# A change to a kernel

A Trainium2 kernel in raw Bass. Each change is traced through the code before it is run; then its result is given, and at the end why.

## The inputs

From the reference program:

~~~python
D_MODEL = 1024
BATCH = 1
SEQ = 1024
DEPTH = 2
DEC_BATCH = 8
DEC_SEQ = 8
PAST_LEN = 1024
PAGE_SIZE = 128
HEAD_DIM = 64
BLK = 128
DILATED = ((128, 1), (512, 4), (2048, 16))
N_DIL = len(DILATED)
H_A = D_MODEL // (2 * HEAD_DIM)
D_A = H_A * HEAD_DIM
QKV_A = N_DIL * 3 * D_A
D_B = D_MODEL // 2
GROUP_CH = 16
G_B = D_B // GROUP_CH
N_STATE = 64
H_C = D_MODEL // HEAD_DIM
KV_C = H_C // 4
WIN_C = 128
D_FF = 4 * D_MODEL
D_PLE = 256
N_AB = (DEPTH + 1) // 2
N_C = DEPTH // 2
RMS_EPS = 1e-6
NEG_INF = -1e30
kernel_name = 'hybrid_dilated_s5_sinkswa_decoder_step'
~~~

The reference program's inputs, by name, type and shape:

~~~text
x_prompt: float32 [1, 1024, 1024]
x_sample: float32 [8, 8, 1024]
cache_a1_kv: float32 [1, 8, 2, 128, 8, 64]
cache_a2_kv: float32 [1, 8, 2, 512, 8, 64]
cache_a3_kv: float32 [1, 8, 2, 1024, 8, 64]
state_b_re: float32 [1, 8, 32, 64]
state_b_im: float32 [1, 8, 32, 64]
cache_c_kv: float32 [1, 8, 2, 128, 4, 64]
p_prompt: float32 [2, 1, 1024, 256]
p_sample: float32 [2, 8, 8, 256]
w_in_ab: float32 [1, 1024, 5120]
w_out_ab: float32 [1, 1024, 1024]
ssm_a_re: float32 [1, 32, 64]
ssm_a_im: float32 [1, 32, 64]
ssm_log_dt: float32 [1, 32]
ssm_b_re: float32 [1, 32, 64, 16]
ssm_b_im: float32 [1, 32, 64, 16]
ssm_c_re: float32 [1, 32, 16, 64]
ssm_c_im: float32 [1, 32, 16, 64]
ssm_d: float32 [1, 512]
w_glu: float32 [1, 512, 512]
b_glu: float32 [1, 512]
w_in_c: float32 [1, 1024, 1536]
sinks_c: float32 [1, 16]
w_out_c: float32 [1, 1024, 1024]
g_pre_mix: float32 [2, 1024]
g_post_mix: float32 [2, 1024]
g_pre_ffn: float32 [2, 1024]
g_post_ffn: float32 [2, 1024]
g_ple: float32 [2, 1024]
w_ff1: float32 [2, 1024, 4096]
w_ff2: float32 [2, 4096, 1024]
w_ple: float32 [2, 256, 1024]
w_ple_gate: float32 [2, 1024, 1024]
~~~

## The kernel

This version passes the check below. Parts that the changes do not touch are left out, as marked.

~~~python
from contextlib import ExitStack, contextmanager
import concourse.bass as bass
from concourse import mybir
from concourse.alu_op_type import AluOpType as ALU
F32 = mybir.dt.float32
F32R = mybir.dt.float32r
ACT = mybir.ActivationFunctionType
AX = mybir.AxisListType.X
P = 128
D_MODEL = 1024
KC = D_MODEL // P
HEAD_DIM = 64
N_STATE = 64
H_A = 8
H_C = 16
NB, NS = 8, 8
SAMPLE = NB * NS
# ... lines 18 to 23 left out
SEEN = (128, 512, 512)
# ... lines 25 to 35 left out
W_U, W_QKV, W_GLU, W_OUT = 0, 2, 20, (21, 69)
W_FF, W_PLE, W_GATE = (25, 73), (57, 105), (59, 107)
W_QC, W_KC, W_VC, N_SLOTS = 63, 67, 68, 111
# ... lines 39 to 42 left out
UNITS = ([4] * 2 + ([4] * 2 + [2] * 4) * 3 + [4] + [2] * 4 + [2] + [2, 8] * 15 + [8] + [0, 8] + [2] * 4
         + [2] * 5 + [4] + [2] * 4 + [2] + [2, 8] * 15 + [8] + [0, 8] + [2] * 4)
assert len(UNITS) == N_SLOTS
UNITS_AT = [sum(UNITS[:s]) for s in range(N_SLOTS + 1)]
# ... lines 47 to 50 left out
def buffer_of(slot):
    return (slot - sum(w <= slot for w in W_PLE)) % 2
class Count:
    def __init__(self, sem):
        self.sem, self.base, self.extra = sem, 0, 0
    @property
    def at(self):
        return self.base + self.extra
    def add(self, n=1):
        self.extra += n
        return self.at
@contextmanager
def turns(eng, n, per):
    start = {c: c.at for c in per}
    with eng.Fori(0, n) as i:
        for c, k in per.items():
            c.base, c.extra = start[c] + i * k, 0
        yield i
    for c, k in per.items():
        assert c.extra == k, (c.sem, c.extra, k)
        c.base, c.extra = start[c] + n * k, 0
def build(nc, a):
# ... lines 73 to 84 left out
    with ExitStack() as ctx:
        def region(name, cols, *stages):
            made = []
            for stage in stages:
                with ExitStack() as s:
                    for n, c, dt in stage:
                        made.append(s.enter_context(nc.sbuf_tensor(n, [P, c], dt)))
                    assert sum(c for _, c, _ in stage) <= cols, (name, stage)
# ... lines 93 to 96 left out
        def sem(name):
            return ctx.enter_context(nc.semaphore(name))
# ... lines 99 to 146 left out
            [("hv", 2 * ST * S5_COLS, F32), ("ut", 32 * (N_BLK + NB), F32), ("rx", 4 * 1024, F32), ("ys", 512, F32),
             ("ubs", L_BLK * 512, F32)],
            [("e5", 12 * T, F32), ("zb", 4 * T, F32)])
        kt_sb = (kt_sb0, kt_sb1)
        psum = ctx.enter_context(nc.psum_tensor("psum", [P, 8, 512], F32))
        raw_in, hi_made, split, slot_done = sem("raw_in"), sem("hi_made"), sem("split"), sem("slot_done")
        full, free = sem("full"), (sem("free0"), sem("free1"))
        const_in = sem("const_in")
        x_half, x_in, x_out, x_made = sem("x_half"), sem("x_in"), sem("x_out"), sem("x_made")
        sq_made, sq_used, sums_read, inv_made = sem("sq_made"), sem("sq_used"), sem("sums_read"), sem("inv_made")
        tail_mm, tail_sq, tail_out, sig_made, kc_used, rst_mm = (
            sem(n) for n in ("tail_mm", "tail_sq", "tail_out", "sig_made", "kc_used", "rst_mm"))
# ... lines 159 to 164 stand in the diff
        ss_max, vec_arg = sem("ss_max"), sem("vec_arg")
        out_done, kept, v_out, v_turned = sem("out_done"), sem("kept"), sem("v_out"), sem("v_turned")
        sx_in, kv_used, mask_in = sem("sx_in"), sem("kv_used"), sem("mask_in")
        k_in, v_in = (sem("k_in0"), sem("k_in1")), (sem("v_in0"), sem("v_in1"))
        qb_made, ss_mm, ss_masked, ss_exp, ss_norm = (sem(n) for n in ("qb_made", "ss_mm", "ss_masked", "ss_exp", "ss_norm"))
        st_mm, st_taken, spv_mm, spv_taken = (sem(n) for n in ("st_mm", "st_taken", "spv_mm", "spv_taken"))
        ssm_in, vec_act, u_out, ca_made, bt_made, bt_mm, b_evict, k_mm, k_evict, k_made, t_made, ca_parked, b_parked, k_parked, t_parked = (
            sem(n) for n in ("ssm_in", "vec_act", "u_out", "ca_made", "bt_made", "bt_mm", "b_evict", "k_mm", "k_evict",
                             "k_made", "t_made", "ca_parked", "b_parked", "k_parked", "t_parked"))
        kz_in, ub_in, bm_in, ubs_in, t_in, h0_in, d_in, ca_in, ys_out, ys_in = (
            sem(n) for n in ("kz_in", "ub_in", "bm_in", "ubs_in", "t_in", "h0_in", "d_in", "ca_in", "ys_out", "ys_in"))
        ut_mm, ut_act, ut_dve, v_mm, v_taken, ys_mm, ys_taken, hp_made, y_mm, y_taken, turn_mm, state_out = (
            sem(n) for n in ("ut_mm", "ut_act", "ut_dve", "v_mm", "v_taken", "ys_mm", "ys_taken", "hp_made", "y_mm",
                             "y_taken", "turn_mm", "state_out"))
        w_dif, w_exp, comb_made, so_made, mix_back, mix_high, mix_low = (
            sem(n) for n in ("w_dif", "w_exp", "comb_made", "so_made", "mix_back", "mix_high", "mix_low"))
        mix_out = (sem("mix_out0"), sem("mix_out1"))
        og_loaded = (sem("og_loaded0"), sem("og_loaded1"))
        def tiles(t, n):
            return t[:, :].rearrange("p (n c) -> p n c", n=n)
        XA, XD, TMP = tiles(xa, KC), tiles(xd, KC), tiles(tmp, 2)
# ... lines 186 to 204 left out
        QST, QCST = tiles(q_st, 8), tiles(qc_st, 16)
# ... lines 206 to 208 left out
        def prompt_cols(g, i):
            if g == 0:
                return lambda x: x[:, :, bass.ds(SAMPLE + i * P, P)]
            if g == 1:
                return lambda x: x[:, :, bass.ds(SAMPLE + i[1] * 512 + i[0], P, 4)]
            return lambda x: x[:, :, bass.ds(SAMPLE + i, P, 8)]
        def key_cols(g, i, nk):
            if nk == 1:
                return prompt_cols(g, i)
# ... lines 218 to 222 left out
        def over_tiles(eng, g, per_tile, tile):
            if g == 1:
                def pair(i, first, last):
                    tile((i, 0), 1, None if first else ((i - 1, 1), 2), ((i, 1), 2))
# ... lines 227 to 231 left out
            else:
# ... lines 233 to 236 left out
                first = 2 - g // 2
                with turns(eng, 7 - first, per_tile) as i:
                    tile(i + first, nk, (i + (first - 1), nk), (i + (first + 1), nk))
                tile(7, nk, (6, nk), None)
        class Units:
            def __init__(self):
                self.full, self.done, self.free = Count(full), Count(slot_done), (Count(free[0]), Count(free[1]))
            def wait(self, eng, last):
                c = self.done if last else self.full
                eng.wait_ge(c.sem, c.add())
# ... lines 247 to 255 left out
            def per(self, *slots):
# ... lines 257 to 262 left out
        N_A_STEPS, N_C_STEPS = 3 * 8 * 4, 8 * 8
        @block.sync
        def _(sp):
            spl, stored, units = Count(split), Count(out_done), Units()
            made, oout, keeps = Count(o_made), Count(o_out), Count(kept)
            xin, xout, xm = Count(x_in), Count(x_out), Count(x_made)
            fed = [0]
            def feed(slot, first=False):
                if not first:
                    sp.wait_ge(split, spl.add())
                src = a["wall"][bass.ds(slot, 1), :, :].rearrange("a p n -> p (a n)")
                sp.dma_start(w_raw[:, :], src).then_inc(raw_in, 16)
            def feed_to(end):
                n = end - fed[0]
                if not fed[0]:
                    feed(0, first=True)
# ... lines 279 to 289 left out
            sp.dma_start(XA[:, 0:4, :], a["xT"][:, 0:4, :]).then_inc(x_half, 16)
            sp.dma_start(XA[:, 4:8, :], a["xT"][:, 4:8, :]).then_inc(x_in, 16)
# ... lines 292 to 323 left out
            for g in range(3):
                first = W_QKV + 6 * g
                feed_to(first + 4)
# ... lines 327 to 334 left out
                feed_to(first + 5)
# ... lines 336 to 344 left out
                if g == 0:
                    sp.wait_ge(ca_made, 1)
                    sp.dma_start(s5_ca, ca_e[:, :]).then_inc(ca_parked, 16)
                    feed_to(first + 6)
# ... lines 349 to 352 left out
                    feed_to(first + 7)
# ... lines 354 to 356 left out
                feed_to(first + 8)
                units.all_free(sp)
                store(a["okp"][g], XA[:, 4:8, PADS - w:PADS])
                store(a["oks_new"][g], XA[:, 4:8, 0:SAMPLE])
                sp.dma_start(qk_keep[:, g, :, :], XA[:, :, 0:SAMPLE]).then_inc(kept, 16)
                keeps.add(32)
                feed_to(first + 9)
                def tile(i, nk, before, after, g=g):
                    sp.wait_ge(o_made, made.add())
# ... lines 366 to 369 left out
                    elif g == 1:
# ... lines 371 to 379 left out
                else:
                    for t in range(8):
# ... lines 382 to 384 left out
                        elif t == 4:
# ... lines 386 to 390 left out
            sp.wait_ge(pv_mm, N_A_STEPS)
# ... lines 392 to 395 left out
            used, smm, masked = Count(kv_used), Count(ss_mm), Count(ss_masked)
# ... lines 397 to 456 left out
            for layer in range(2):
# ... lines 458 to 468 left out
                sp.dma_start(x_keep, XA).then_inc(x_out, 16)
# ... lines 470 to 495 left out
                if layer == 0:
                    feed_to(W_GATE[0] + 6)
                    sp.wait_ge(x_in, xin.at)
                    for m in range(KC):
                        sp.wait_ge(x_made, xm.add())
                        sp.dma_start(x_keep[:, m, :], XA[:, m, :]).then_inc(x_out, 16)
                        xout.add(16)
                    feed_to(W_VC + 4)
                    sp.wait_ge(slot_done, W_VC + 1)
                    sp.wait_ge(free[0], UNITS_AT[W_VC + 1] // 2)
                    sp.wait_ge(free[1], UNITS_AT[W_VC + 1] // 2)
# ... lines 507 to 510 left out
                    sp.wait_ge(o_made, made.add(8))
# ... lines 512 to 515 left out
                else:
                    feed_to(N_SLOTS)
                    for m in range(KC):
                        sp.wait_ge(x_made, xm.add())
                        store(a["yT"][:, m, :], XA[:, m, :])
            sp.wait_ge(out_done, stored.at)
            sp.wait_ge(x_out, xout.at)
            sp.wait_ge(o_out, oout.at)
            sp.wait_ge(kept, keeps.at)
        @block.gpsimd
        def _(pool):
            def split_slot(slot, high, low):
                pool.wait_ge(raw_in, 16 * (slot + 1))
# ... lines 529 to 535 stand in the diff
                    continue
                if slot >= 2:
                    earlier = slot - 2 - any(slot - 2 <= w < slot for w in W_PLE)
                    pool.wait_ge(slot_done, earlier + 1)
                for layer in range(2):
                    if slot == W_FF[layer] + 1:
                        pool.wait_ge(lo_made, LO_MIXED[layer] + 16)
                    elif slot == W_GATE[layer]:
                        pool.wait_ge(whole_sum, (5, 14)[layer])
                    elif slot == W_GATE[layer] + 1:
                        pool.wait_ge(lo_made, LO_MIXED[layer] + 24 + 2 * FF_BLOCKS + 24)
                split_slot(slot, w_hi[buffer_of(slot)], w_lo[buffer_of(slot)])
        @block.tensor
# ... lines 549 to 556 stand in the diff
            def whole_sums():
                pe.wait_ge(part_added, added.add(8))
                pe.wait_ge(free[0], u.free[0].at)
                for c in range(3):
                    mm = pe.matmul(UNIT[0][:, c, :], mean[:, :], rs[:, c * CH:(c + 1) * CH], start=True, stop=True)
                mm.then_inc(whole_sum, 1)
                pe.wait_ge(sums_read, rms.add())
            def halves(slot, kcs):
                return [t[buffer_of(slot)][:, 0:2048].rearrange("p (k c) -> p k c", k=kcs) for t in (w_hi, w_lo)]
            def slot_ready():
                pe.wait_ge(split, spl.add())
            def mean_square(c, tail):
                cols = slice(c * CH, c * CH + CH)
# ... lines 570 to 580 left out
            def part_of_unit(slot, m, kc, c, XH, XL):
                WH, WL = halves(slot, KC)
# ... lines 583 to 592 left out
            def mixed_tail(slot):
                slot_ready()
                both_units_free()
                for c in range(3):
                    for m in range(2):
                        for kc in range(KC):
                            mm = part_of_unit(slot, m, kc, c, HH, HL)
                        if c == 2:
                            mm.then_inc(slot_done if m else full, 1)
                        elif m:
# ... lines 603 to 605 left out
            def arrive(slot, XH, XL, tail):
                slot_ready()
                both_units_free()
                for c in range(3):
                    pe.wait_ge(sums_read, rms.at + 2 + c)
                    for kc in range(KC):
# ... lines 612 to 615 left out
                        for m in range(2):
                            mm = part_of_unit(slot, m, kc, c, XH, XL)
# ... lines 618 to 622 left out
            def features(slot, XH, XL, kcs=KC, n_units=2, done=1, arriving=False, after={}, kcs_used=False):
                WH, WL = halves(slot, kcs)
                for m in range(n_units):
                    cols = slice(m * P, m * P + P)
                    s = m % 2
                    late(free[s], u.free[s].at)
                    u.free[s].add()
                    for kc in range(kcs):
                        if arriving and m == 0:
                            pe.wait_ge(lo_made, lo.add())
                        for w, x in ((WH, XH), (WL, XH), (WH, XL)):
                            first, last = kc == 0 and w is WH and x is XH, kc == kcs - 1 and x is XL
                            for c in range(3):
                                mm = pe.matmul(UNIT[s][:, c, :], w[:, kc, cols], x[:, kc, c * CH:(c + 1) * CH],
                                               start=first, stop=last)
# ... lines 638 to 645 left out
                    if m in after:
                        after[m]()
            def values(slot, XT=HH, XT_LO=HL, arriving=False):
                WH, WL = halves(slot, KC)
                for n, tt in enumerate(((0, 1, 2), (3, 4, 5), (6, 7), (8,))):
# ... lines 651 to 653 left out
                    tokens = [(lambda x: x[:, :, 0:P]) if t == 8 else prompt_cols(0, t) for t in tt]
                    def part_of(c, kc):
                        XH, XL = tokens[c](XT), tokens[c](XT_LO)
# ... lines 657 to 675 left out
            def slot_pairs(n, first, XH, XL, arriving=False):
                if arriving:
                    for k in range(2):
                        slot_ready()
                        features(first + k, XH, XL, arriving=k == 0)
                    n -= 1
                with turns(pe, n, {spl: 2, **u.per(2, 2)}):
                    for k in range(2):
                        slot_ready()
                        features(first + k, XH, XL)
            def attend(g, heads, keys, vals):
                steps, per_kv = heads // 2, 1 if heads == H_A else 4
                staged = QST if heads == H_A else QCST
# ... lines 689 to 695 stand in the diff
                            h = 2 * k + hh
                            kt = h // 2 if per_kv == 1 else h // 8
                            mm = pe.matmul(psum[:, k % 2, hh * 256:hh * 256 + nk * P], staged[:, h, :], K[:, kt],
                                           start=True, stop=True)
                        mm.then_inc(s_mm, 1)
                    def turn(k, nk):
                        pe.wait_ge(exp_made, n_exp.add())
                        m = n_ptt.add()
                        late(pt_taken, m - 2)
                        for hh in range(2):
                            for kb in range(nk):
                                o = (k % 2) * 512 + hh * 256 + kb * P
                                mm = pe.transpose(psum[:, 2 + k % 2, hh * 256 + kb * P:hh * 256 + kb * P + P],
                                                  pr[:, o:o + P], ident[:, :])
                        mm.then_inc(pt_mm, 1)
                    def weigh(k, i, nk):
                        if k == 0:
                            late(o_made, n_o.add() - 1)
                        pe.wait_ge(pt_taken, n_pv.add())
                        for hh in range(2):
                            h = 2 * k + hh
                            c = (h // per_kv) * HEAD_DIM
                            for kb in range(nk):
                                t = value_tile(g, i) - (nk - 1 - kb)
                                o = (k % 2) * 512 + hh * 256 + kb * P
                                mm = pe.matmul(psum[:, 4 + h // 8, (h % 8) * HEAD_DIM:(h % 8 + 1) * HEAD_DIM],
                                               pt[:, o:o + P], vals[:, bass.ds(t, 1), c:c + HEAD_DIM],
                                               start=kb == 0, stop=kb == nk - 1)
                        mm.then_inc(pv_mm, 1)
                    def outputs_turned():
                        pe.wait_ge(o_made, n_o.at)
# ... lines 727 to 732 left out
                    for k in range(steps):
# ... lines 734 to 736 left out
                        elif before:
                            turn(steps - 2 + k, before[1])
                        if k >= 3:
                            if k == 3 and before and heads == H_C:
                                outputs_turned()
                            weigh(k - 3, i, nk)
                        elif before:
                            weigh(steps - 3 + k, *before)
                    if not after:
                        turn(steps - 2, nk)
                        weigh(steps - 3, i, nk)
                        turn(steps - 1, nk)
                        weigh(steps - 2, i, nk)
# ... lines 750 to 758 stand in the diff
            whole_sums()
            for k in range(2):
                slot_ready()
                values(W_U + k, arriving=k == 0)
            for g in range(3):
                for k in range(2):
                    slot_ready()
                    values(W_QKV + 6 * g + k)
                if g == 0:
                    pe.wait_ge(ca_made, 1)
                    pe.wait_ge(bt_made, 1)
# ... lines 770 to 777 left out
                    for r in range(4):
                        if r:
                            pe.wait_ge(k_evict, 2 * r)
                        for k in range(4):
                            for c in range(2):
                                for h in range(2):
                                    rows = slice(64 * h, 64 * h + 64)
                                    mm = pe.matmul(psum[0:16, 6 + h, k * P:k * P + P], BB[rows, c, 4 * r + k, :],
                                                   CAE[rows, c, 4 * r + k, 0:8, :], start=c == 0, stop=c == 1)
                        mm.then_inc(k_mm, 1)
                slot_pairs(2, W_QKV + 6 * g + 2, HH, HL)
# ... lines 789 to 791 left out
                attend(g, H_A, XA[:, 4:8, :], V)
            pe.wait_ge(sx_in, 48)
            pe.wait_ge(o_made, n_o.at)
            KSN, VSN = tiles(ks_new, 12), tiles(vs_new, 3)
            QB, PT = qb[:, :].rearrange("p (g b c) -> p g b c", g=3, b=2), tiles(sp_t, 12)
            qbm, kin, vin, ssm_, sse, stt_, spt_ = Count(qb_made), [Count(s) for s in k_in], [Count(s) for s in v_in], Count(ss_masked), Count(ss_norm), Count(st_taken), Count(spv_taken)
            som = Count(so_made)
            def pair_scores():
# ... lines 800 to 802 left out
                late(ss_masked, ssm_.add() - 1)
# ... lines 804 to 807 left out
                for n in range(6):
                    g = n % 3
                    bank, first, width = (0, P + 64 * g, 64) if n < 3 else (g, 0, SEEN[g])
                    for b in range(2):
                        for j in range(4):
                            keys = KSN[:, 4 * g + j, :] if n < 3 else KK[g][b][:, j, :]
                            mm = pe.matmul(psum[32 * j:32 * j + 32, bank, first:first + width], QB[:, g, b, 32 * j:32 * j + 32], keys,
# ... lines 815 to 828 left out
            def pair_outputs():
                pe.wait_ge(spv_taken, spt_.add() - 1)
                for b in range(2):
                    pe.wait_ge(v_in[b], vin[b].add(208))
                    vb = tiles((va, v_sb)[b], 9)
                    for n in range(12):
                        rows = slice(0, 64 if n < 3 else P)
                        for j in range(4):
                            v = VSN[0:64, n, j * P:(j + 1) * P] if n < 3 else vb[:, n - 3, j * P:(j + 1) * P]
                            mm = pe.matmul(psum[32 * j:32 * j + 32, 6, b * P:b * P + P], PT[rows, n, 32 * j:32 * j + 32], v,
# ... lines 839 to 875 left out
            def block_outputs(r, bank, rows_out, cols, states):
                for k in range(4):
# ... lines 878 to 881 left out
                    for c in range(2):
                        for h in range(2):
                            rows = slice(64 * h, 64 * h + 64)
                            mm = pe.matmul(psum[0:rows_out, bank + h, k * P:k * P + P], states(c, j)[rows], CA[rows, c, j, 1:9, :],
# ... lines 886 to 890 left out
            for r in range(4):
# ... lines 892 to 895 left out
                block_outputs(r, 4 + 2 * (r % 2), NB, slice(N_BLK, N_BLK + NB), lambda c, j: H0[:, c, j, :]).then_inc(ys_mm, 1)
            for z in range(2):
# ... lines 898 to 901 left out
                for r in (2 * z, 2 * z + 1):
                    block_outputs(r, 2 * r, P, slice(0, N_BLK), lambda c, j: HV[:, c, j, 0:N_BLK]).then_inc(y_mm, 1)
# ... lines 904 to 926 left out
            features(W_GLU, ZH, ZL, kcs=4, n_units=4, after={k: lambda k=k: mixed_pair(k) for k in range(4)})
# ... lines 928 to 930 left out
            for layer in range(2):
                if layer == 1:
# ... lines 933 to 936 left out
                    features(W_QC, HL, HH, arriving=True, after={0: first_sums})
# ... lines 938 to 940 left out
                    for t in range(9):
                        first = 0 if t == 8 else SAMPLE + t * P
                        mm = pe.transpose(psum[:, 6, 8 * t:8 * t + 8], rs[0:8, first:first + P], ident[0:8, 0:8])
# ... lines 944 to 946 left out
                    features(W_KC, HL, HH)
                    slot_ready()
                    values(W_VC, HL, HH)
                    u.all_free(pe)
                    attend(0, H_C, KCT, VC)
# ... lines 952 to 984 left out
                def ff_up(slot):
                    slot_ready()
                    features(slot, HH, HL)
                    lo.add(2)
                def ff_down(slot, h):
                    slot_ready()
                    pe.wait_ge(lo_made, lo.at - (0 if slot == up + 31 else 2))
                    features(slot, HIDH[h], HIDL[h], kcs=2, n_units=8)
                arrive(up, HH, HL, True)
                lo.add(2)
                with turns(pe, 7, {spl: 4, lo: 4, **u.per(2, 8, 2, 8)}):
# ... lines 996 to 1008 left out
                features(W_PLE[layer] + 1, PH, PL, kcs=2, n_units=8, done=2,
                         after={1: two_chunks, 2: lambda: mean_square(2, False)})
# ... lines 1011 to 1017 left out
        def _(act):
            u, squ, lo, scl, tails, rd = Units(), Count(sq_used), Count(lo_made), Count(scaled), Count(tail_mm), Count(sums_read)
            xm, own = Count(x_made), Count(act_own)
            n_s, n_max, n_ptx, n_pt, n_pv, n_o, n_sc = (Count(s) for s in (s_mm, max_made, pt_mm, pt_mm, pv_mm, o_made, w_dif))
            n_turn, n_out = Count(turned), Count(o_out)
            def late(sem_, value):
                if not (isinstance(value, int) and value <= 0):
                    act.wait_ge(sem_, value)
# ... lines 1026 to 1028 left out
            def inverse_root(dst):
                act.wait_ge(sums_read, rd.at)
                act.activation(dst, dst, ACT.Exp, scale=-0.5).then_inc(inv_made, 1)
# ... lines 1032 to 1038 left out
            def part(kc, half, squares=TMP):
                late(part_added, parts.add() - 2)
                act.activation(squares[:, half, :], XA[:, kc, :], ACT.Square)\
                    .then_inc(part_made, 1)
            parts, wholes, squr = Count(part_added), Count(whole_sum), Count(sq_used)
            def high(dst, src, ready, n):
                act.wait_ge(ready, n)
                act.activation(dst, src, ACT.Copy).then_inc(hi_act, 1)
# ... lines 1047 to 1050 left out
            def take(dst, m, last, func=ACT.Copy, **kw):
                u.wait(act, last)
                act.activation(chunked(dst), UNIT[m % 2], func, **kw).then_inc(free[m % 2], 1)
                u.free[m % 2].add()
            def take_pairs(n, buf, first=0):
                with turns(act, n, u.per(2, 2)) as i:
                    for k in range(4):
                        take(buf[:, bass.ds(i * 4 + k + first, 1), :].rearrange("p a t -> p (a t)"), k, k % 2 == 1)
            def take_values(buf, cols):
                for n, (t, k) in enumerate(((0, 3), (3, 3), (6, 2), (8, 1))):
                    rows = slice(0, SAMPLE) if n == 3 else slice(0, P)
                    u.wait(act, n == 3)
                    s = n % 2
                    act.activation(buf[rows, t:t + k, cols], psum[rows, 3 * s:3 * s + k, 0:256], ACT.Copy).then_inc(free[s], 1)
# ... lines 1065 to 1079 stand in the diff
                            stage(i, k)
                    def exps(k):
                        act.wait_ge(max_made, n_max.add())
                        late(pt_mm, n_ptx.add() - 2)
                        for hh in range(2):
                            h = 2 * k + hh
                            o = (k % 2) * 512 + hh * 256
                            mm = act.activation(pr[:, o:o + nk * P], sm[:, o:o + nk * P], ACT.Exp, bias=stat[:, h:h + 1],
                                                accum_out=stat[:, 16 + h:17 + h])
                        mm.then_inc(exp_made, 1)
                    def turned_out(k, nk):
                        act.wait_ge(pt_mm, n_pt.add())
                        late(pv_mm, n_pv.add() - 2)
                        o = (k % 2) * 512
                        act.activation(pt[:, o:o + 512].rearrange("p (h c) -> p h c", h=2)[:, :, 0:nk * P],
                                       psum[:, 2 + k % 2, :].rearrange("p (h c) -> p h c", h=2)[:, :, 0:nk * P],
                                       ACT.Copy).then_inc(pt_taken, 1)
                    def outputs_high(i):
                        high(HH[:, :, bass.ds(i * P + SAMPLE, P)],
                             psum[:, 6:8, :].rearrange("p b (k c) -> p (b k) c", c=P), turned, n_turn.add())
                    for k in range(steps):
                        exps(k)
                        if k >= 2:
                            turned_out(k - 2, nk)
                        elif before:
                            turned_out(steps - 2 + k, before[1])
                        if k == 4 and before and heads == H_C:
                            outputs_high(before[0])
                        if k and after:
                            stage(after[0], k - 1)
                    if heads == H_C:
                        act.wait_ge(w_dif, n_sc.add())
                        act.activation(stat[:, 48:64], stat[:, 32:48], ACT.Exp).then_inc(w_exp, 1)
                    if after:
                        stage(after[0], steps - 1)
                    else:
                        turned_out(steps - 2, nk)
                        turned_out(steps - 1, nk)
                        if heads == H_C:
                            outputs_high(i)
                per = {n_s: steps, n_max: steps, n_ptx: steps, n_pt: steps, n_pv: steps}
                if heads == H_C:
                    per |= {n_sc: 1, n_turn: 1}
                over_tiles(act, g, per, tile)
            def vec(v):
                return sc[:, v * ST:(v + 1) * ST]
            act.wait_ge(ssm_in, 32)
            act.activation(vec(V_DT), vec(V_DT), ACT.Exp).then_inc(vec_act, 1)
            for kc in range(KC):
                act.wait_ge(*((x_half, 16) if kc < 4 else (x_in, 16)))
                part(kc, kc % 2)
            act.wait_ge(const_in, 64)
            act.wait_ge(whole_sum, wholes.add())
            log_of(chunked(rs[:, :]), UNIT[0])
            inverse_root(rs[:, :])
            norm_highs()
# ... lines 1136 to 1140 left out
            for k in range(1, 9):
                mm = act.activation(RP[:, :, k], vec(V_X), ACT.Exp, scale=float(k))
            mm.then_inc(vec_act, 1)
            for k in range(2):
                take_values(V, slice(256 * k, 256 * k + 256))
            act.wait_ge(lo_made, lo.at)
            for g in range(3):
# ... lines 1148 to 1152 left out
                for k in range(2):
                    take_values(V, slice(256 * k, 256 * k + 256))
                if g == 0:
                    for r in range(8):
                        act.wait_ge(bt_mm, r + 1)
                        act.activation(bm_e[:, 512 * r:512 * r + 512], psum[:, 6 + r % 2, :], ACT.Copy).then_inc(b_evict, 1)
                    act.wait_ge(b_parked, 16)
                    act.wait_ge(k_parked, 16)
                take_pairs(2, XA)
                u.all_free(act)
                if g == 0:
                    act.wait_ge(zeroed, 1)
                attend(g, H_A)
            smx, stm, kvu = Count(ss_max), Count(st_mm), Count(kv_used)
# ... lines 1167 to 1170 left out
            def pair_probs_turned():
                act.wait_ge(st_mm, stm.add())
                act.wait_ge(kv_used, kvu.at)
                act.activation(PT[0:64, 0:3, :], psum[0:64, 3, 0:384].rearrange("p (g c) -> p g c", g=3), ACT.Copy)
                act.activation(PT[:, 3:11, :], psum[:, 4:6, :].rearrange("p b (n c) -> p (b n) c", c=P), ACT.Copy)
                act.activation(PT[:, 11, :], psum[:, 3, 384:512], ACT.Copy).then_inc(st_taken, 1)
            pair_exp()
            for z in range(4):
# ... lines 1179 to 1182 left out
                act.activation(so[:, :], psum[:, 6, 0:256], ACT.Copy).then_inc(so_made, 1)
# ... lines 1184 to 1186 left out
            for r in range(0, 8, 2):
                act.wait_ge(ut_mm, r + 1)
                act.activation(UT[:, 4 * r:4 * r + 4, 0:N_BLK], psum[:, r % 4, :].rearrange("p (g b) -> p g b", g=4), ACT.Copy).then_inc(ut_act, 1)
            act.wait_ge(ut_mm, 9)
            act.activation(UT[:, :, N_BLK:], psum[:, 4, 0:32 * NB].rearrange("p (g b) -> p g b", g=32), ACT.Copy).then_inc(ut_act, 1)
            act.wait_ge(zeroed, 2)
            for i, (j0, n) in enumerate(V_CHUNKS):
                act.wait_ge(v_mm, i + 1)
                for c in range(2):
                    act.activation(HV[:, c, j0:j0 + n, 1:], psum[:, 2 * (i % 4) + c, 0:n * (N_BLK + NB)].rearrange("p (j b) -> p j b", j=n),
                                   ACT.Copy).then_inc(v_taken, 1)
            def groups(t, r, h):
                return t[:, :, r * P:(r + 1) * P].rearrange("p s (k h c) -> p h k s c", k=4, h=2)[:, h]
            for r in range(4):
                act.wait_ge(ys_mm, r + 1)
                for h in range(2):
                    act.activation(groups(UBS, r, h)[0:NB], psum[0:NB, 4 + 2 * (r % 2) + h, :].rearrange("p (k s c) -> p k s c", k=4, s=NS),
                                   ACT.Copy).then_inc(ys_taken, 1)
            for z in range(2):
                for r in (2 * z, 2 * z + 1):
                    act.wait_ge(y_mm, r + 1)
                    for h in range(2):
                        act.activation(groups(YT, r, h), psum[:, 2 * r + h, :].rearrange("p (k s c) -> p k s c", k=4, s=L_BLK),
                                       ACT.Copy).then_inc(y_taken, 1)
# ... lines 1211 to 1220 left out
            act.wait_ge(zeroed, 3)
# ... lines 1222 to 1227 left out
            for m in range(4):
# ... lines 1229 to 1233 left out
                for b in range(2):
                    act.wait_ge(turned, n_turn.add())
                    act.activation(HH[:, 0:4, SAMPLE + (2 * m + b) * P:SAMPLE + (2 * m + b + 1) * P],
                                   psum[:, 6 + b, :].rearrange("p (k c) -> p k c", c=P), ACT.Copy).then_inc(mix_high, 1)
            high(HH[:, 7, :], TMP[:, 1, :], scaled, scl.add())
            lo.add(4)
            for layer in range(2):
                if layer == 1:
                    act.wait_ge(rst_mm, 1)
                    act.activation(rst[:, :], psum[:, 6, 0:72].rearrange("p (t k) -> p t k", k=8)[:, :, 0], ACT.Copy).then_inc(act_own, 1)
                    act.wait_ge(act_own, own.add())
                    u.skip(2, 2, 2, 2, 2)
                    for n, tt in enumerate(((0, 1, 2), (3, 4, 5), (6, 7), (8,))):
                        rows = slice(0, SAMPLE) if n == 3 else slice(0, P)
                        u.wait(act, n == 3)
                        for c, t in enumerate(tt):
                            mm = act.activation(VC[rows, t, :], psum[rows, 3 * (n % 2) + c, 0:256], ACT.Copy, scale=rst[rows, t:t + 1])
# ... lines 1251 to 1253 left out
                    act.wait_ge(zeroed, 4)
                    attend(0, H_C)
# ... lines 1256 to 1264 left out
                    act.activation(PTC[:, 0:8, :], psum[:, 4:6, :].rearrange("p b (n c) -> p (b n) c", c=P), ACT.Copy)
                    act.activation(PTC[0:64, 8:16, :], psum[0:64, 6:8, :].rearrange("p b (n c) -> p (b n) c", c=P),
                                   ACT.Copy).then_inc(st_taken, 1)
# ... lines 1268 to 1270 left out
                for m in range(6):
                    take(XA[:, m, :], m, m % 2 == 1)
                    act.wait_ge(free[m % 2], u.free[m % 2].at)
                    part(m, m % 2)
                def cut(i):
                    c, kc = divmod(i, KC)
                    return kc, slice(c * CH, c * CH + CH)
                def tail_taken(c):
# ... lines 1279 to 1289 left out
                    for m in range(2):
                        mm = act.activation(XA[:, 6 + m, cols], UNIT[m][:, c, :], ACT.Copy)
# ... lines 1292 to 1296 left out
                def high_of(X, kind, i):
                    kc, cols = cut(i)
                    act.wait_ge(x_made, xm.add())
                    act.activation(X[:, kc, cols], XA[:, kc, cols], ACT.Copy, scale=G[:, layer, kind, kc:kc + 1]).then_inc(hi_act, 1)
                def square_of(i):
                    kc, cols = cut(i)
                    late(sq_used, squ.add() - 6)
                    act.activation(SQ[:, i % 6, :], XA[:, kc, cols], ACT.Square).then_inc(sq_made, 1)
# ... lines 1305 to 1307 left out
                for i in range(24):
# ... lines 1309 to 1311 left out
                    elif i == 13:
                        inverse_of_parts(2)
                    elif i == 21:
# ... lines 1315 to 1318 left out
                    elif i >= 10:
# ... lines 1320 to 1334 left out
                with turns(act, 7, {lo: 4, own: 4, **u.per(2, 8, 2, 8)}):
# ... lines 1336 to 1345 left out
                for m in range(8):
# ... lines 1347 to 1352 left out
                    elif m == 2:
# ... lines 1354 to 1369 left out
                for m in range(8):
# ... lines 1371 to 1374 left out
                    if layer == 0:
                        late(part_added, parts.add() - 1)
                        act.activation(sq7, XA[:, m, :], ACT.Square).then_inc(part_made, 1)
                        act.activation(HL[:, m, :], XA[:, m, :], ACT.Copy, scale=G[:, 1, 0, m:m + 1]).then_inc(hi_act, 1)
# ... lines 1379 to 1383 left out
        def _(dve):
            u, lo, hi, own = Units(), Count(lo_made), Count(hi_act), Count(dve_own)
            sig, touts, inv_ = Count(sig_made), Count(tail_out), Count(inv_made)
            xin = Count(x_in)
            xin.add(16)
            n_s, n_exp, n_pv, n_out, n_we, n_turn = (Count(s) for s in (s_mm, exp_made, pv_mm, o_out, w_exp, turned))
# ... lines 1390 to 1392 left out
            def late(sem_, value):
                if not (isinstance(value, int) and value <= 0):
                    dve.wait_ge(sem_, value)
# ... lines 1396 to 1412 left out
            pm, pa = Count(part_made), Count(part_added)
            def inverse():
                dve.wait_ge(inv_made, inv_.add())
            def normalise(layer, kind):
                inverse()
                first = lo.at
                for kc in range(KC + 1):
                    if kc < KC:
                        if kc >= 2:
                            dve.wait_ge(lo_made, first + kc - 1)
                        dve.scalar_tensor_tensor(TMP[:, kc % 2, :], XA[:, kc, :], G[:, layer, kind, kc:kc + 1], rs[:, :],
# ... lines 1424 to 1426 left out
            def low_scaled(dst, layer, kind, kc, cols, high_):
                dve.wait_ge(hi_act, hi.add())
                dve.scalar_tensor_tensor(dst[:, kc, cols], XA[:, kc, cols], G[:, layer, kind, kc:kc + 1], high_[:, kc, cols].bitcast(F32),
                                         ALU.mult, ALU.subtract).then_inc(lo_made, 1)
                lo.add()
            def residual(layer, kind, X, high_, low_, tail):
                dve.wait_ge(x_in, xin.add(16))
                def cut(i):
                    c, kc = divmod(i, KC)
                    return c, kc, slice(c * CH, c * CH + CH)
                def scale(i):
# ... lines 1438 to 1446 left out
                    dve.scalar_tensor_tensor(XA[:, kc, cols], XA[:, kc, cols], G[:, layer, kind, kc:kc + 1], rs[:, cols],
                                             ALU.mult, ALU.mult).then_inc(dve_own, 1)
                    own.add()
                def add_old(i, scaled_since):
                    c, kc, cols = cut(i)
                    dve.wait_ge(dve_own, own.at - scaled_since)
                    dve.tensor_tensor(XA[:, kc, cols], XA[:, kc, cols], X[:, kc, cols], ALU.add).then_inc(x_made, 1)
# ... lines 1454 to 1458 left out
                for i in range(26):
                    between_pieces = i % KC == 0
                    if i < 24 and not between_pieces:
                        scale(i)
# ... lines 1463 to 1466 left out
                    if i < 24 and between_pieces:
                        scale(i)
                inverse()
            xmd = Count(x_made)
            def attend(g, heads):
                steps = heads // 2
                def sums_done(last):
                    sums = stat[:, 16:16 + heads]
                    if heads == H_C:
                        dve.wait_ge(w_exp, n_we.add())
                        step(dve.tensor_tensor(sums, sums, stat[:, 48:64], ALU.add))
                    else:
                        dve.wait_ge(exp_made, last)
                        late(o_out, n_out.at)
                        dve.tensor_copy(o_st[:, 512:520], sums)
                        dve.tensor_copy(o_st[:, 520:528], stat[:, 0:8])
                    step(dve.reciprocal(stat[:, 64:64 + heads], sums))
                def outputs():
                    dve.wait_ge(pv_mm, n_pv.add(steps))
                    inv = stat[:, 64:64 + heads].unsqueeze(2).broadcast_to([P, heads, HEAD_DIM])
                    if heads == H_A:
                        dst, n = o_st[:, 0:512], n_out.add(16)
                    else:
                        late(turned, n_turn.at)
                        n_turn.add()
                        dst = on_c[:, :]
                    dve.tensor_tensor(dst.rearrange("p (h d) -> p h d", h=heads),
                                      psum[:, 4:4 + heads // 8, :].rearrange("p b (h d) -> p (b h) d", h=8), inv, ALU.mult)\
                        .then_inc(o_made, 1)
# ... lines 1496 to 1498 left out
                def tile(i, nk, before, after):
                    for k in range(steps):
                        dve.wait_ge(s_mm, n_s.add())
                        done = n_exp.at
                        late(exp_made, n_exp.add() - 2)
                        out = sm[:, (k % 2) * 512:(k % 2) * 512 + 512].rearrange("p (h c) -> p h c", h=2)[:, :, 0:nk * P]
                        m = mask[:, 2 * P:3 * P] if g == 2 else mask[:, 2 * P - nk * P:2 * P]
                        dve.tensor_tensor(out, psum[:, k % 2, :].rearrange("p (h c) -> p h c", h=2)[:, :, 0:nk * P],
                                          m.unsqueeze(1).broadcast_to([P, 2, nk * P]), ALU.add).then_inc(s_masked, 1)
                        if k == 0 and before:
                            sums_done(done)
                        dve.wait_ge(s_masked, n_mk.add())
                        red = dve.tensor_reduce(stat[:, 2 * k:2 * k + 2], out, AX, ALU.max, negate=True)
                        if heads == H_C:
# ... lines 1513 to 1516 left out
                        if k == 2 and before:
                            outputs()
                        if k == 5 and before:
                            outputs_low(before[0])
                    if heads == H_C:
                        dve.wait_ge(max_made, n_s.at)
                        dve.tensor_tensor(stat[:, 32:48], param[:, C_SINK:C_SINK + 16], stat[:, 0:16], ALU.add).then_inc(w_dif, 1)
                    if not after:
                        sums_done(n_exp.at)
                        outputs()
                        if heads == H_C:
                            outputs_low(i)
                per = {n_s: steps, n_exp: steps, n_mk: steps, n_pv: steps}
                if heads == H_A:
                    per[n_out] = 16
                else:
                    per |= {own: steps + 2, n_we: 1, n_turn: 1, hi: 1, lo: 1}
                if heads == H_A:
                    per[own] = 1
                over_tiles(dve, g, per, tile)
# ... lines 1537 to 1678 left out
            dve.memset(QST, 0.0).then_inc(zeroed, 1)
# ... lines 1680 to 1686 left out
            dve.wait_ge(pv_mm, N_A_STEPS)
            step(dve.memset(qb[:, :], 0.0))
            OAS = tiles(oas, 4)
            def pair_queries(z):
                late(ss_mm, ssm_.at)
                for b in range(2):
                    for par in range(2):
                        rows = slice(64 * par, 64 * par + 64)
# ... lines 1695 to 1711 left out
            def pair_taken(z):
                dve.wait_ge(spv_mm, spv.add())
                for par in range(2):
                    rows = slice(64 * par, 64 * par + 64)
# ... lines 1716 to 1760 left out
            dve.memset(HV[:, :, :, 0:1], 0.0).then_inc(zeroed, 1)
# ... lines 1762 to 1800 left out
            dve.memset(ZB[:, :, PADS:T], 0.0).then_inc(zeroed, 1)
# ... lines 1802 to 1806 left out
            for m in range(4):
                dve.wait_ge(free[m % 2], UNITS_AT[W_GLU] // 2 + m // 2 + 1)
# ... lines 1809 to 1817 left out
            for layer in range(2):
                if layer == 1:
# ... lines 1820 to 1822 left out
                    for m in range(8):
                        u.wait(dve, m % 2 == 1)
                        dve.tensor_tensor(chunked(XA[:, m, :]), UNIT[m % 2], chunked(rs[:, :]), ALU.mult).then_inc(free[m % 2], 1)
                        u.free[m % 2].add()
                        if m == 0:
                            dve.memset(qc_st[:, :], 0.0).then_inc(zeroed, 1)
# ... lines 1829 to 1837 left out
                    dve.wait_ge(s_mm, N_A_STEPS + N_C_STEPS)
# ... lines 1839 to 1892 left out
                def ff_down(add_parts=False, between={}):
                    for m in range(8):
# ... lines 1895 to 1897 left out
                        dve.tensor_tensor(chunked(XA[:, m, :]), chunked(XA[:, m, :]), UNIT[m % 2], ALU.add).then_inc(free[m % 2], 1)
# ... lines 1899 to 1925 left out
                for m in range(8):
# ... lines 1927 to 1938 left out
                    dve.tensor_tensor(XA[:, m, :], XA[:, m, :], TMP[:, m % 2, :], ALU.add).then_inc(x_made, 1)
# ... lines 1940 to 1943 left out
def _layouts(i):
# ... lines 1945 to 1959 left out
    def columns(slot, w):
        for c in range(0, w.shape[1], 256):
            slot = put(slot, w[:, c:c + 256])
# ... lines 1963 to 2084 left out
~~~

## The check

Each version is built for the chip and then run in the instruction-level simulator with its race detector on. The run must end, and the outputs must be finite and agree with the reference within bounds. A version can fail by a data race, a semaphore race, a deadlock, NaN or inf, wrong values, a read of memory that it has not written, or a refusal by the build. The simulator fills memory that was never written with NaN and refuses most reads of bytes that still belong to an earlier tile.

## Change 1, to the kernel above

~~~diff
--- before.py
+++ after.py
@@ -159,6 +159,7 @@
         part_made, part_added, whole_sum = sem("part_made"), sem("part_added"), sem("whole_sum")
         scaled, hi_act, lo_made = sem("scaled"), sem("hi_act"), sem("lo_made")
         dve_own, act_own = sem("dve_own"), sem("act_own")
+        q_pool = sem("q_pool")
         q_ready, s_mm, s_masked, max_made, exp_made = (sem(n) for n in ("q_ready", "s_mm", "s_masked", "max_made", "exp_made"))
         pt_mm, pt_taken, pv_mm, o_made, o_out = (sem(n) for n in ("pt_mm", "pt_taken", "pv_mm", "o_made", "o_out"))
         turned, zeroed = sem("turned"), sem("zeroed")
@@ -529,7 +530,38 @@
                 pool.tensor_copy(high[:, :], w_raw[:, :]).then_inc(hi_made, 1)
                 pool.wait_ge(hi_made, slot + 1)
                 pool.tensor_tensor(low[:, :], w_raw[:, :], high[:, :].bitcast(F32), ALU.subtract).then_inc(split, 1)
+            def queries(g, heads, t):
+                steps = heads // 2
+                scored = (8 * g + t - 1) * steps if heads == H_A else N_A_STEPS + (t - 1) * steps
+                i = (t // 2, t % 2) if g == 1 else t
+                for k in range(steps):
+                    if t or g:
+                        pool.wait_ge(s_mm, scored + k + 1)
+                    for par in (range(2) if heads == H_A else ((k // 2) % 2,)):
+                        rows = slice(64 * par, 64 * par + 64)
+                        q = prompt_cols(g, i)(XA[:, k:k + 1, :])[rows]
+                        mm = pool.tensor_scalar((QST if heads == H_A else QCST)[rows, 2 * k + par:2 * k + par + 1, :], q,
+                                                HEAD_DIM ** -0.5, None, ALU.mult)
+                    mm.then_inc(q_pool, 1)
+            def queries_around(slot, first, g, heads, n_zeroed):
+                if slot not in (first + 1, first + 2):
+                    return
+                steps, scored = heads // 2, (8 * g * 4 if heads == H_A else N_A_STEPS)
+                pool.wait_ge(split, slot)
+                if slot == first + 1:
+                    pool.wait_ge(zeroed, n_zeroed)
+                    pool.wait_ge(free[0], UNITS_AT[first if heads == H_A else W_KC] // 2)
+                    pool.wait_ge(free[1], UNITS_AT[first if heads == H_A else W_KC] // 2)
+                    queries(g, heads, 0)
+                    pool.wait_ge(q_pool, scored + steps)
+                else:
+                    for t in range(1, 8):
+                        queries(g, heads, t)
+                    pool.wait_ge(q_pool, scored + 8 * steps)
             for slot in range(N_SLOTS):
+                for g in range(3):
+                    queries_around(slot, W_QKV + 6 * g + 6, g, H_A, 1)
+                queries_around(slot, W_VC + 1, 0, H_C, 4)
                 if slot in W_PLE:
                     pool.wait_ge(lo_made, LO_MIXED[W_PLE.index(slot)] + 24 + 2 * FF_BLOCKS)
                     split_slot(slot, side_hi, side_lo)
@@ -549,8 +581,8 @@
         def _(pe):
             u, spl = Units(), Count(split)
             sqm, rms, lo, added, tsq = Count(sq_made), Count(sums_read), Count(lo_made), Count(part_added), Count(tail_sq)
-            n_q, n_s, n_mask, n_exp, n_ptt, n_pt, n_pv, n_o = (
-                Count(s) for s in (q_ready, s_mm, s_masked, exp_made, pt_taken, pt_mm, pv_mm, o_made))
+            n_q, n_qp, n_s, n_mask, n_exp, n_ptt, n_pt, n_pv, n_o = (
+                Count(s) for s in (q_ready, q_pool, s_mm, s_masked, exp_made, pt_taken, pt_mm, pv_mm, o_made))
             def late(sem_, value):
                 if not (isinstance(value, int) and value <= 0):
                     pe.wait_ge(sem_, value)
@@ -689,7 +721,9 @@
                 def tile(i, nk, before, after):
                     K = key_cols(g, i, nk)(keys)
                     def scores(k):
-                        pe.wait_ge(q_ready, n_q.add())
+                        pe.wait_ge(q_pool, n_qp.add())
+                        if heads == H_C:
+                            pe.wait_ge(q_ready, n_q.add())
                         m = n_mask.add()
                         late(s_masked, m - 2)
                         for hh in range(2):
@@ -750,9 +784,9 @@
                         weigh(steps - 1, i, nk)
                         if heads == H_C:
                             outputs_turned()
-                per = {n_q: steps, n_mask: steps, n_exp: steps, n_ptt: steps, n_pv: steps, n_o: 1}
+                per = {n_qp: steps, n_mask: steps, n_exp: steps, n_ptt: steps, n_pv: steps, n_o: 1}
                 if heads == H_C:
-                    per[lo] = 1
+                    per |= {lo: 1, n_q: steps}
                 over_tiles(pe, g, per, tile)
                 pe.wait_ge(o_made, n_o.at)
             pe.wait_ge(const_in, 64)
@@ -1065,15 +1099,14 @@
                     u.free[s].add()
             def attend(g, heads):
                 steps = heads // 2
-                staged = QST if heads == H_A else QCST
                 def stage(i, k):
-                    late(s_mm, n_s.add() - steps)
-                    for par in range(2):
-                        rows = 64 * (par if heads == H_A else (k // 2) % 2)
+                    n_s.add()
+                    if heads == H_C:
+                        late(s_mm, n_s.at - steps)
+                        par, rows = 1 - (k // 2) % 2, 64 * ((k // 2) % 2)
                         q = prompt_cols(g, i)(XA[:, k:k + 1, :])[64 * par:64 * par + 64]
-                        mm = act.activation(staged[rows:rows + 64, 2 * k + par:2 * k + par + 1, :], q, ACT.Copy,
-                                            scale=HEAD_DIM ** -0.5)
-                    mm.then_inc(q_ready, 1)
+                        act.activation(QCST[rows:rows + 64, 2 * k + par:2 * k + par + 1, :], q, ACT.Copy,
+                                       scale=HEAD_DIM ** -0.5).then_inc(q_ready, 1)
                 def tile(i, nk, before, after):
                     if not before:
                         for k in range(steps):
~~~

### Trace

1. Hunks in order.
   - Hunk 1 adds the semaphore `q_pool`.
   - Hunk 2 adds `queries` and `queries_around` on GpSimd. They read XA, write QST or QCST, wait on `s_mm`, `split`, `zeroed`, `free[0]`, `free[1]` and `q_pool`, and are called at slots first+1 and first+2.
   - Hunk 3 gives TensorE the count `n_qp`.
   - Hunk 4 makes `scores` wait on `q_pool`, and on `q_ready` only for H_C.
   - Hunk 5 changes `per`: `n_qp` always, `n_q` for H_C only.
   - Hunk 6 removes ScalarE staging for H_A and halves it for H_C.

2. Semaphore supply. The printed declarations come to roughly 112 names, and one more stays under the 256 on the core, of which some are reserved. GpSimd touches only SBUF here (`XA`, `QST`, `QCST`), so the PSUM ban is not met. `tensor_scalar(out, q, HEAD_DIM ** -0.5, None, ALU.mult)` has an immediate scalar and a 64-partition operand starting at 0 or 64. Input and output keep the same partitions, so each core stays on its own rows. The allocations of `q_st`, `qc_st` and `xa` are left out; ScalarE wrote the same destinations from the same source, and GpSimd already writes the split tensors used by matmuls.

3. Are the right bytes written for H_A? The old code, for par 0 and 1, read rows 64·par of chunk k and wrote the same rows at index 2k+par. The new loop does the same for both values of par. For g=1 the tile index is `(t // 2, t % 2)`: t=0..7 gives (0,0),(0,1),(1,0)…(3,1), matching `pair`, whose previous tile is (i−1,1) and whose following one is (i,1). For g=2 and g=0, t is the column index, as in `tile(i + first, ...)` up to `tile(7, ...)`.

4. Are all H_C halves covered? The old destination rows were 64·((k//2)%2) for both par values. GpSimd takes par=(k//2)%2: k=0 index 0 rows 0–63, k=2 index 5 rows 64–127, k=7 index 15 rows 64–127. ScalarE takes `par = 1 - (k // 2) % 2`: k=0 index 1, source rows 64–127 to rows 0–63; k=2 index 4, source rows 0–63 to rows 64–127. Every head is written once, with no overlap, and the partition-crossing half remains on ScalarE.

5. Counts. `q_pool` rises by 4 per H_A tile: 32 per group, 96 in total; H_C adds 8 per tile, ending at 160. `n_qp` persists across calls and adds 1 per `scores`. `q_ready` now starts at 0 in H_C, where both sides count 64. In `turns`, `per` holds `n_qp: steps` and, for H_C, `n_q: steps`, so `c.extra == k` holds. On ScalarE, `n_s.add()` still runs once per `stage`, so `n_s: steps` stays balanced, and `late(s_mm, n_s.at - steps)` has the old value.

6. Is the source ready at t=0? For g=0, first=8 and `UNITS_AT[8]` = 8+8+8 = 24, so both free semaphores must reach 12. Four-unit slots and two-unit slots split evenly, so that is every unit before slot 8, including the Q and K takes. TensorE reads keys from XA[:,4:8] after `q_pool`, which therefore carries that ordering as well. In H_C the limit is `UNITS_AT[W_KC]`, covering slots 63–66, whose eight takes are VectorE's `XA[:, m, :]` writes. Later free increments follow TensorE's own free waits, so they cannot stand in for missing ones.

7. Is the zero fill ordered? `zeroed` 1 is the QST memset. Increments 2 and 3 are HV and ZB, and 4 is `qc_st`. The calls pass 1 and 4, the same values ScalarE waits for.

8. Can QST be overwritten early? For g=0, t=1, k=0, `scored`=0 and the wait is `s_mm` ≥ 1, tile 0 step 0. At a middle trip, g=1, t=0, k=3: `scored`=28, wait 32, the last scores of group 0. At the last, g=2, t=7, k=3: `scored`=(16+6)·4=88, wait 92, tile 6 step 3. H_C t=7, k=7: 96+48+8=152, tile 6's last step. Each matches the matmuls that read indices 2k and 2k+1.

9. The increment rides on the second `par` instruction only: does it cover the first? Par 0 uses cores 0–3 and par 1 cores 4–7. The Trainium skill's "GPSIMD Engine Reference" says consecutive instructions do not synchronise the cores, but also that each core starts the next instruction only after its share, and that completion needs all eight, idle cores sending a dummy request. An increment on the second thus follows the first. The two instructions touch different partitions, so no cross-core read arises.

10. Does GpSimd block something TensorE needs? For g=0 the loop splits slot 8, then at slot 9 waits `split` ≥ 9 (slots 0–8), stages tile 0 and splits slot 9. At slot 10 it waits `split` ≥ 10 and stages tiles 1–7. Attention 0 follows the pairs ending at slot 7, so it needs no split beyond 7. The sync queue feeds slot 9 after `split` 9 and slot 10 after `split` 10, both reachable. It is then free to store outputs, which releases `o_out`. For g=2 the slots are 20, 21 and 22: `feed_to(23)` needs `split` 22, slot 21, which only waits for tile 0 and slot 19.

11. Could the `zeroed` 1 wait close a cycle? VectorE's lines before the QST memset are left out. The printed parking DMA of `s5_ca` precedes `feed_to(first + 6)`; other parking lines are not fully visible. The sync queue reaches everything before `feed_to(first + 9)` with only slot 8 split, and that split has no new wait. No printed edge runs from slot 9's split to that memset.

12. H_C progress: slot 69 is split, slot 70 waits for tile 0 and slot 71 for the remaining tiles. `feed_to(W_VC + 4)` ends at slot 70, needing `split` 70, slot 69. TensorE's last slot before attention is 68, already split. No cycle appears.

13. Removed waits: ScalarE no longer waits on `s_mm` in H_A. Its other accesses keep `max_made`, `pt_mm` and `pv_mm`. It next overwrites XA in `take_pairs` of g+1, after `full` from TensorE, which follows all scores and hence all `q_pool` increments. Reuse after group 2 follows `pv_mm` 96, likewise downstream of GpSimd's reads. TensorE running ahead is still bounded by `late(s_masked, m - 2)`, `late(pt_taken, m - 2)` and `late(o_made, ...)`.

14. Weighing: no printed line yields a certain fault. The riskiest access is GpSimd's staging over QST while TensorE reads it, closed by `pool.wait_ge(s_mm, scored + k + 1)`. The remaining doubt is a hidden VectorE or sync dependence on a later split. The forecast is a pass.

Verdict before the run: it passes the check (chance of passing: 83 in 100).

### Result

The version passed the check. It also gave the right result on a Trainium2 chip.

## Why change 1 passed

A near version failed with a data race:

~~~text
RaceCondition: Serialization hazard (Pool instruction with Q7 core 4 reading SBUF partitions 64-79 then Pool instruction with Q7 core 0 reading SBUF partitions 64-79): the earlier instruction is Pool instruction #23 and engine Pool is only synchronized with Pool instructions through #22 when the current instruction issues; two Q7 cores both reading, or both writing, the same 16 SBUF partitions at the same time can corrupt data and hang the Pool engine (seen on trn2 hardware). Make the Pool engine wait for the earlier instruction's completion before it issues the current one.
Earlier instruction:
[cut]
~~~

From that version to this one (the hunks that bear on the fault; 6 others are left out):

~~~diff
--- before.py
+++ after.py
@@ -160,4 +160,5 @@
         scaled, hi_act, lo_made = sem("scaled"), sem("hi_act"), sem("lo_made")
         dve_own, act_own = sem("dve_own"), sem("act_own")
+        q_pool = sem("q_pool")
         q_ready, s_mm, s_masked, max_made, exp_made = (sem(n) for n in ("q_ready", "s_mm", "s_masked", "max_made", "exp_made"))
         pt_mm, pt_taken, pv_mm, o_made, o_out = (sem(n) for n in ("pt_mm", "pt_taken", "pv_mm", "o_made", "o_out"))
@@ -538,11 +538,15 @@
                     if t or g:
                         pool.wait_ge(s_mm, scored + k + 1)
-                    for par in range(2):
-                        rows = 64 * (par if heads == H_A else (k // 2) % 2)
-                        q = prompt_cols(g, i)(XA[:, k:k + 1, :])[64 * par:64 * par + 64]
-                        mm = pool.tensor_scalar(staged[rows:rows + 64, 2 * k + par:2 * k + par + 1, :], q, HEAD_DIM ** -0.5,
-                                                None, ALU.mult)
-                    mm.then_inc(q_ready, 1)
+                    for par in (range(2) if heads == H_A else ((k // 2) % 2,)):
+                        rows = slice(64 * par, 64 * par + 64)
+                        q = prompt_cols(g, i)(XA[:, k:k + 1, :])[rows]
+                        mm = pool.tensor_scalar((QST if heads == H_A else QCST)[rows, 2 * k + par:2 * k + par + 1, :], q,
+                                                HEAD_DIM ** -0.5, None, ALU.mult)
+                    mm.then_inc(q_pool, 1)
             def queries_around(slot, first, g, heads, n_zeroed):
+                if slot not in (first + 1, first + 2):
+                    return
+                steps, scored = heads // 2, (8 * g * 4 if heads == H_A else N_A_STEPS)
+                pool.wait_ge(split, slot)
                 if slot == first + 1:
                     pool.wait_ge(zeroed, n_zeroed)
@@ -550,7 +554,9 @@
                     pool.wait_ge(free[1], UNITS_AT[first if heads == H_A else W_KC] // 2)
                     queries(g, heads, 0)
-                elif slot == first + 2:
+                    pool.wait_ge(q_pool, scored + steps)
+                else:
                     for t in range(1, 8):
                         queries(g, heads, t)
+                    pool.wait_ge(q_pool, scored + 8 * steps)
             for slot in range(N_SLOTS):
                 for g in range(3):
~~~

The weak place is Pool's change of start partition. The weight split has its cores counted from partition 0, so core 4 reads partitions 64-79. `queries` with `par` = 1 starts at 64, so core 0 reads the same 64-79. The rule comes from the message: the earlier instruction must have completed before the later one issues.

Three waits hold this. `pool.wait_ge(split, slot)` waits for every earlier split: for g=0, 9 at slot 9 and 10 at slot 10. The waits `pool.wait_ge(q_pool, scored + steps)` and `scored + 8 * steps` (4 and 32 for g=0) complete the staging before the next `tensor_copy`. Between the two `par` instructions the partitions are disjoint.

The near version had none of these waits. Its message names core 4, then core 0, on 64-79, with Pool synchronized only through #22. Likely #23 is a split's `tensor_tensor`, since `pool.wait_ge(hi_made, slot + 1)` covers only the copy before it, and the later instruction is the `par` = 1 `tensor_scalar`. The reverse order, staging then split, was not run without its wait. The dedicated `q_pool` makes that second wait possible: in this version ScalarE increments `q_ready` for half the H_C heads.

The trace in hindsight. The forecast was right, but the trace missed the main risk. Its ordering and progress checks in steps 6 to 8, 10 and 11 recount correctly. Step 12 has one number wrong: `feed_to(W_VC + 4)` is `feed_to(72)`, which ends at slot 71 and needs `split` 71, slot 70. That split waits only for tile 0's staging and for slot 68, so the step's conclusion stands.

Step 9 is false: "par 1 cores 4–7". Counted from start 64, they are cores 0-3. It compared only the two `par` instructions, never staging against the neighbouring splits. Step 2's "each core stays on its own rows" is false likewise: partitions 64-79 belong to core 4 in a split and core 0 in staging. Step 10 mentions the `split` wait only for progress, and no step assigns the closing `q_pool` waits a purpose.

Step 11 rested on left-out VectorE and sync lines; the pass settles its deadlock doubt, and step 2's doubt about legality.

To carry over. When Pool work with a nonzero start partition is placed among full-partition Pool instructions, map cores from each operand's start and find a completion wait at every change where different cores reach the same 16 partitions.
